# A change to a kernel

A Trainium2 kernel in Tile. Each change is traced through the code before it is run; then its result is given, and at the end why.

## The inputs

From the reference program:

~~~python
D_MODEL = 1024
BATCH = 1
SEQ = 256
DEPTH = 1
CHUNK = 64
CONV_K = 4
GDN_HEADS = D_MODEL // 128
GDN_DK = 128
GDN_DV = 128
GDN_QK = GDN_HEADS * GDN_DK
GDN_V = GDN_HEADS * GDN_DV
GDN_CONV_CH = 2 * GDN_QK + GDN_V
SSD_P = 64
SSD_HEADS = D_MODEL // SSD_P
SSD_G = 2
SSD_N = 128
SSD_INNER = SSD_HEADS * SSD_P
SSD_BC = SSD_G * SSD_N
SSD_CONV_CH = SSD_INNER + 2 * SSD_BC
MIX_WIDTH = GDN_V + SSD_INNER
IN_WIDTH = GDN_CONV_CH + GDN_V + 2 * GDN_HEADS + SSD_INNER + SSD_CONV_CH + SSD_HEADS
N_EXPERTS = 32
TOP_K = 4
D_FF = D_MODEL
SWIGLU_ALPHA = 1.702
SWIGLU_LIMIT = 7.0
EXPERT_BLOCK = 128
EPS = 1e-6
kernel_name = "hybrid_gdn_ssd_moe_adaln_block"
_first_inputs = setup_inputs
_narrow_inputs = setup_inputs
~~~

The reference program's inputs, by name, type and shape:

~~~text
x: float32 [1, 256, 1024]
c: float32 [1, 1024]
ada_w: float32 [1, 1024, 6144]
ada_b: float32 [1, 6144]
norm1_g: float32 [1, 1024]
norm2_g: float32 [1, 1024]
w_in: float32 [1, 1024, 6688]
gdn_conv_w: float32 [1, 4, 3072]
gdn_a_log: float32 [1, 8]
gdn_dt_bias: float32 [1, 8]
gdn_norm_g: float32 [1, 128]
ssd_conv_w: float32 [1, 4, 1536]
ssd_conv_b: float32 [1, 1536]
ssd_a_log: float32 [1, 16]
ssd_dt_bias: float32 [1, 16]
ssd_d: float32 [1, 16]
ssd_norm_g: float32 [1, 1024]
w_out: float32 [1, 2048, 1024]
router_w: float32 [1, 1024, 32]
router_b: float32 [1, 32]
moe_w_gu: float32 [1, 32, 1024, 2048]
moe_b_gu: float32 [1, 32, 2048]
moe_w_down: float32 [1, 32, 1024, 1024]
moe_b_down: float32 [1, 32, 1024]
final_g: float32 [1024]
~~~

## The kernel

This version passes the check below. Parts that the changes do not touch are left out, as marked.

~~~python
from contextlib import ExitStack
import concourse.bass as bass
import concourse.tile as tile
from concourse import mybir
from concourse._compat import with_exitstack
import concourse._compat as _compat
def _warn_once_fixed(msg, *args, **kwargs):
    pass
_compat.warn_once_per_call_stack = _warn_once_fixed
_compat.log.warn_once_per_call_stack = _warn_once_fixed
try:
    import concourse.bass as _b
    _b.log.warn_once_per_call_stack = _warn_once_fixed
except Exception:
    pass
FT = mybir.dt.float32
I32 = mybir.dt.int32
BF = mybir.dt.bfloat16
FR = mybir.dt.float32r
AF = mybir.ActivationFunctionType
OP = mybir.AluOpType
PSUM = bass.MemoryType.PSUM
AX = mybir.AxisListType
D = 1024
KT = D // 128
SEQ = 256
NH = 8
NS = 16
NE = 32
EPS = 1e-6
CAP = 64
XCAP = 32
XMAX = (SEQ - CAP) // XCAP
RING = 5
RING2 = 14
@with_exitstack
def trunk_kernel(ctx: ExitStack, tc: tile.TileContext, x, c, ada_w, ada_b, norm1_g, norm2_g, w_in,
# ... lines 38 to 41 left out
    V, S, T, G = nc.vector, nc.scalar, nc.tensor, nc.gpsimd
    dbg = dbg or {}
    def dump(name, ap):
        if name in dbg:
            nc.gpsimd.dma_start(dbg[name], ap)
    const = ctx.enter_context(tc.tile_pool(name="const", bufs=1))
    ring = ctx.enter_context(tc.tile_pool(name="ring", bufs=RING))
    front = ExitStack()
    gd = front.enter_context(tc.tile_pool(name="gdn", bufs=1))
    fr = front.enter_context(tc.tile_pool(name="front", bufs=1))
    fc = front.enter_context(tc.tile_pool(name="frontc", bufs=1))
    ps = front.enter_context(tc.tile_pool(name="psum", bufs=1, space=PSUM))
    ps2 = front.enter_context(tc.tile_pool(name="psum2", bufs=1, space=PSUM))
    def load(src, shape, pool=ring, rows=128):
        w = pool.tile([128, 2048], FT, name="w", tag="w")
        n = 1
        for s in shape:
            n *= s
        v = w[:, :n]
        if len(shape) == 2:
            v = v.rearrange("p (a b) -> p a b", a=shape[0])
        nc.sync.dma_start(v[:rows], src)
        return v
    def pmm():
        return ps2.tile([128, 512], FT, name="mm", tag="mm", bufs=2)
    def pg():
        return ps.tile([128, 512], FT, name="g", tag="g", bufs=4)
    def piv():
        return ps2.tile([128, 2, 512], FT, name="iv", tag="iv", bufs=1)
    def ts(t):
        return slice(t * 128, t * 128 + 128)
    crows = fc.tile([8, 128], FT)
    nc.sync.dma_start(crows, c.rearrange("o (a p) -> (o a) p", p=128))
    ROW = {}
    def load_rows(tile_, col0, queue, what):
        r = 0
        for name, ap, n in what:
            queue.dma_start(tile_[r:r + n], ap.rearrange("o (a p) -> (o a) p", p=128))
            ROW[name] = col0 + r
            r += n
    rows = fc.tile([56, 128], FT)
    load_rows(rows, 0, nc.sync, (("n1", norm1_g, 8), ("ab", ada_b, 48)))
    xt = const.tile([128, 2, D], FT)
# ... lines 85 to 88 left out
    scratch = fr.tile([128, 2048], FT, name="scratch", tag="xT")
    taken = [0]
    def tmp(n, dt=FT):
        taken[0] += n
        v = scratch[:, taken[0] - n:taken[0]]
        return v if dt is FT else v.bitcast(dt)
    ji = tmp(128, I32)
    G.iota(ji, pattern=[[1, 128]], base=0, channel_multiplier=-1)
# ... lines 97 to 100 left out
    rows2 = const.tile([48, 128], FT)
    load_rows(rows2, 64, nc.gpsimd, (("n2", norm2_g, 8), ("scb", ssd_conv_b, 12), ("sng", ssd_norm_g, 8),
                                     ("gng", gdn_norm_g, 1), ("fg", final_g.rearrange("(o d) -> o d", o=1), 8)))
    wbd = fc.tile([128, KT, 32], FT)
    nc.gpsimd.dma_start(wbd[:, :, 0:16], w_in[:, :, 4096:4112].rearrange("o (k p) n -> p (o k) n", p=128))
    nc.gpsimd.dma_start(wbd[:, :, 16:32], w_in[:, :, 6672:6688].rearrange("o (k p) n -> p (o k) n", p=128))
    prow = fc.tile([1, 96], FT)
    r0 = 0
    PR = {}
# ... lines 110 to 118 left out
    rw = fc.tile([128, KT, NE], FT)
    nc.gpsimd.dma_start(rw, router_w.rearrange("o (k p) e -> p (o k) e", p=128))
    ident = const.tile([128, 128], FT)
    V.tensor_scalar(ident, ji, 0.0, None, op0=OP.is_equal)
    incl = fc.tile([128, 128], FT)
    V.tensor_scalar(incl, ji, 0.0, None, op0=OP.is_ge)
    after = fc.tile([128, 128], FT)
    V.tensor_scalar(after, ji, 0.0, None, op0=OP.is_lt)
    before = fc.tile([128, 128], FT)
    V.tensor_scalar(before, ji, 0.0, None, op0=OP.is_gt)
    ones = fc.tile([128, 128], FT)
    V.memset(ones, 1.0)
    half = fc.tile([128, 2, 128], FT)
# ... lines 132 to 134 left out
    colc = fc.tile([128, 4], FT)
# ... lines 136 to 139 left out
    quarter = fc.tile([128, 128], FT)
# ... lines 141 to 144 left out
    V.tensor_scalar(s64, pcol_i, 63, None, op0=OP.bitwise_and)
    x64 = tmp(64, I32)
    V.tensor_tensor(x64, l64, s64, op=OP.bitwise_xor)
    l64f = const.tile([128, 64], FT)
# ... lines 149 to 153 left out
    incl64 = fc.tile([128, 64], FT)
    V.tensor_tensor(incl64, l64f, s64f, op=OP.is_ge)
    id64 = fc.tile([128, 64], FT)
    V.tensor_tensor(id64, l64f, s64f, op=OP.is_equal)
    lt64 = tmp(64)
    V.tensor_tensor(lt64, l64f, s64f, op=OP.is_lt)
    after_b = fc.tile([128, 128], FT)
# ... lines 161 to 165 left out
    for b in (1, 2, 4, 8, 16, 32):
        V.tensor_scalar(lvl, x64f, float(b), None, op0=OP.is_ge)
        m = fc.tile([128, 64], FT, name=f"mls{b}")
        V.scalar_tensor_tensor(m, x64f, float(2 * b), lvl, op0=OP.is_lt, op1=OP.mult)
        mls[b] = m
        if b == 1:
            m1sl = fc.tile([128, 64], FT)
            V.tensor_tensor(m1sl, m, incl64, op=OP.mult)
        V.tensor_tensor(m, m, lt64, op=OP.mult)
    def rsqrt(v, shape, pool, name):
        y = pool.tile(shape, FT, name=name + "y")
        t = pool.tile(shape, FT, name=name + "t")
        yi = y.bitcast(I32)
        V.tensor_scalar(yi, v.bitcast(I32), 1, None, op0=OP.logical_shift_right)
        V.tensor_scalar(yi, yi, -1.0, float(0x5F3759DF), op0=OP.mult, op1=OP.add)
        for it in range(3):
            V.tensor_tensor(t, y, y, op=OP.mult)
            V.scalar_tensor_tensor(t, t, -0.5, v, op0=OP.mult, op1=OP.mult)
            V.scalar_tensor_tensor(y, t, 1.5, y, op0=OP.add, op1=OP.mult)
        return y
    cact = fc.tile([128, KT], FT)
    cth = fc.tile([128, KT], FT)
# ... lines 188 to 191 left out
    V.tensor_scalar(cact, cact, 0.5, None, op0=OP.mult)
    cols = fc.tile([128, 128], FT)
    def to_cols(r, n, c0):
        p = pg()
        T.transpose(p[:, :n], r[:n], ident[:n, :n])
        V.tensor_copy(cols[:, c0:c0 + n], p[:, :n])
    to_cols(rows, 56, 0)
    def col(name, n):
        return cols[:, ROW[name]:ROW[name] + n]
    def row_bcast(p, r, n, start):
        src, r = (rows2[:37], r - 64) if r >= 64 else (rows[:56], r)
        m = src.shape[0]
        for i in range(n):
            T.matmul(p[:, ts(i)], ident[:m, r + i:r + i + 1].to_broadcast([m, 128]), src,
                     start=start, stop=start or i == n - 1)
    A1 = fc.tile([128, KT], FT)
    sh1 = fc.tile([128, KT], FT)
    A2 = const.tile([128, KT], FT)
    sh2 = const.tile([128, KT], FT)
    g1b = fc.tile([128, D], FT)
    g2p = {cap: const.tile([128, D * cap // 128], FT, name=f"g2p{cap}") for cap in (CAP, XCAP)}
    units, issued, done, oacc = [], [0], [0], []
    class Job:
        def __init__(self, unit, i):
            self.unit, self.i = unit, i
        def split(self):
            u, i = self.unit, self.i
            w = u.half(i)
            self.wh = fr.tile([128, 1024], FR, name="wh", bufs=2)
            S.activation(u.shaped(self.wh), w, AF.Copy)
            self.wl = fr.tile([128, 1024], FR, name="wl", bufs=2)
# ... lines 223 to 229 left out
        def mm(self, part):
            self.unit.mm(self, part)
        def post(self):
            self.unit.post(self)
    class Win:
        def __init__(self, c0, *use):
            self.c0, self.use = c0, use
            self.jobs = [Job(self, i) for i in range(2)]
        def load(self):
            self.w = load(win_src[:, :, self.c0:self.c0 + 256], [KT, 256])
        def half(self, i):
            return self.w[:, :, ts(i)]
        def shaped(self, v):
            return v.rearrange("p (k m) -> p k m", k=KT)
        def mm(self, job, part):
            wh, wl = self.shaped(job.wh), self.shaped(job.wl)
            if part == 0:
                job.p = pmm()[:, :SEQ]
            for k in range(part * KT // 2, (part + 1) * KT // 2):
                for j, (a, b) in enumerate(((wh, 0), (wh, 1), (wl, 0))):
                    T.matmul(job.p, a[:, k], hs[:, b, k], start=(k == 0 and j == 0), stop=(k == KT - 1 and j == 2))
        def post(self, job):
            self.use[job.i](job.p)
    class Ada:
        def __init__(self, c0, finish):
            self.c0, self.finish = c0, finish
            self.jobs = []
        def load(self):
            self.w = load(ada_src[:, :, self.c0:self.c0 + 256], [KT, 256])
        def run(self, tensor=True):
            a = self.a = fr.tile([128, 256], FT, name="adas", bufs=2)
            if tensor:
# ... lines 262 to 267 left out
                S.activation(a, p[:, :256], AF.Copy)
            else:
                V.tensor_scalar(a, self.w[:, 0], cact[:, 0:1], None, op0=OP.mult)
                for k in range(1, KT):
                    V.scalar_tensor_tensor(a, self.w[:, k], cact[:, k:k + 1], a, op0=OP.mult, op1=OP.add)
            self.over = quarter if tensor else ones
            self.w = None
            issue(self.n + 1 + RING)
    def ada_cols(u, dst):
        p = pg()
        for i in range(2):
            T.matmul(p[:, i:i + 1], u.a[:, ts(i)], u.over[:, 0:1], start=True, stop=True)
        V.tensor_tensor(dst, p[:, 0:2], col("ab", 48)[:, u.c0 // 128:u.c0 // 128 + 2], op=OP.add)
    def ada_rows(u, dst):
        p = pg()
        T.matmul(p[:, :256], u.over, u.a, start=True, stop=False)
        row_bcast(p, ROW["ab"] + u.c0 // 128, 2, False)
        for d, r in dst:
            S.activation(d, p[r, :256], AF.Copy)
    class Wout:
        def __init__(self, nn, kp):
            self.nn, self.kp = nn, kp
            self.jobs = [Job(self, i) for i in range(2)]
        def load(self):
            self.w = load(wout_src[:, 4 * self.kp:4 * self.kp + 4, self.nn * 512:self.nn * 512 + 512], [4, 512])
        def half(self, i):
            return self.w[:, 2 * i:2 * i + 2]
        def shaped(self, v):
            return v.rearrange("p (k m) -> p k m", k=2)
        def mm(self, job, t):
            wh, wl = self.shaped(job.wh), self.shaped(job.wl)
            k0 = 4 * self.kp + 2 * job.i
            if k0 == 0 and t == 0:
                if self.nn:
                    oacc.append([pmm(), pmm()])
                else:
                    p2 = piv()
                    oacc.append([p2[:, 0], p2[:, 1]])
            for i in range(2):
                k = k0 + i
                y = (ygs if k < 8 else yss)[:, :, k % 8]
                for j, (a, b) in enumerate(((0, wh), (0, wl), (1, wh))):
                    T.matmul(oacc[self.nn][t], y[:, a, ts(t)], b[:, i], start=(k == 0 and j == 0),
                             stop=(k == 15 and j == 2))
        def post(self, job):
            if self.kp == 3 and job.i == 1:
                residual(self.nn)
    def issue(n):
        while issued[0] < min(n, len(units)):
            units[issued[0]].load()
            issued[0] += 1
# ... lines 319 to 345 left out
    def finish_ada(kind, c0, dst):
        u = Ada(c0, None)
        u.finish = lambda: kind(u, dst)
        return u
    pieces = []
    for j in range(4):
# ... lines 352 to 355 left out
    for j in range(4):
        dst = []
        for cap in (CAP, XCAP):
            i, c0 = divmod(256 * j, D * cap // 128)
            r = slice(i * cap, i * cap + cap)
            dst.append((g2p[cap][r, c0:c0 + 256], r))
        pieces.append(finish_ada(ada_rows, 5 * D + 256 * j, dst))
    def conv(p, wc, bias, dst):
        acc = fr.tile([128, SEQ], FT, name="cacc", tag="cacc", bufs=2)
        S.activation(acc, p, AF.Identity, bias=(0.0 if bias is None else bias), scale=wc(3))
        for s in (1, 2, 3):
            V.scalar_tensor_tensor(acc[:, s:], p[:, :SEQ - s], wc(3 - s), acc[:, s:], op0=OP.mult, op1=OP.add)
        th = fr.tile([128, SEQ], FT, name="cth", bufs=2)
        S.activation(th, acc, AF.Tanh)
        if len(dst.shape) == 3:
            th, acc = (v.rearrange("p (c l) -> p c l", l=64) for v in (th, acc))
        V.scalar_tensor_tensor(dst, th, 1.0, acc, op0=OP.add, op1=OP.mult)
    def gate2(p, dst):
        th = fr.tile([128, SEQ], FT, name="cth", bufs=2)
        S.activation(th, p, AF.Tanh, scale=0.5)
        if len(dst.shape) == 3:
            th, p = (v.rearrange("p (c l) -> p c l", l=64) for v in (th, p))
        V.scalar_tensor_tensor(dst, th, 1.0, p, op0=OP.add, op1=OP.mult)
    held = {}
    def hold(key, make):
        if key not in held:
            held[key] = make()
        return held[key]
    def pair_tile(pr, name):
        return hold((pr, name), lambda: gd.tile([128, 4, 2, 64], FT, name=name, bufs=2))
    def gdn_win(pr, kind):
        base = {"kT": 1024, "qT": 0, "vT": 2048, "zp": 3072}[kind]
        def use(hp):
            ct = (base + 256 * pr) // 128 + hp
            def f(p):
                dst = pair_tile(pr, kind)[:, :, hp]
                if kind == "zp":
                    gate2(p, dst)
                else:
                    conv(p, lambda j: cwg[:, j * 24 + ct:j * 24 + ct + 1], None, dst)
            return f
        return Win(base + 256 * pr, use(0), use(1))
    def ssd_win(c0, dst):
        def use(i):
            ct = (c0 - 5136) // 128 + i
            return lambda p: conv(p, lambda j: cws[:, j * 12 + ct:j * 12 + ct + 1], cbs[:, ct:ct + 1], dst(i))
        return Win(c0, use(0), use(1))
    def ssd_gate(qd):
        def use(i):
            return lambda p: gate2(p, hold(("zs", qd), lambda: gd.tile(
                [128, 2, SEQ], FT, name=f"zs{qd}", tag=("zp", "vT", "kT", "qT")[qd], bufs=2))[:, i])
        return Win(4112 + 256 * qd, use(0), use(1))
    def xT_(i):
        return hold("xT", lambda: fr.tile([128, 8, SEQ], FT, name="xT", tag="xT"))[:, i]
    BC = fr.tile([128, 4, SEQ], FT, name="BC")
# ... lines 411 to 425 left out
    y16 = fr.tile([128, 2, 2, D], FT, name="xhT", tag="y16")
    xh = y16[:, 0]
    hT = y16[:, 1].rearrange("p t d -> p (t d)").rearrange("p (k m) -> p k m", k=KT)
    ss1 = fc.tile([128, 2], FT)
# ... lines 430 to 436 left out
    hs = fr.tile([128, 2, KT, SEQ], FR, name="hs", tag="h16")
# ... lines 438 to 457 left out
    cwg = fc.tile([128, 96], FT)
# ... lines 459 to 461 left out
    cws = fc.tile([128, 48], FT)
# ... lines 463 to 465 left out
    cbs = fc.tile([128, 12], FT)
    V.tensor_scalar(cbs, col("scb", 12), 0.5, None, op0=OP.mult)
    gng = fc.tile([128, 1], FT)
    V.tensor_scalar(gng, col("gng", 1), 0.5, None, op0=OP.mult)
    sng = fc.tile([128, 8], FT)
    V.tensor_scalar(sng, col("sng", 8), 0.5, None, op0=OP.mult)
    pb = fc.tile([128, 96], FT)
# ... lines 473 to 475 left out
    def halves(dst, src):
        sv = src.rearrange("p (i h) -> p i h", h=2)
        V.tensor_copy(dst[0:64], sv[0:64, :, 0])
        V.tensor_copy(dst[64:128], sv[64:128, :, 1])
    alh = fc.tile([128, 4], FT)
    halves(alh, pb[:, PR["al"]])
    dbh = fc.tile([128, 4], FT)
    halves(dbh, pb[:, PR["db"]])
    dcol = fc.tile([128, 8], FT)
    halves(dcol, pb[:, PR["sd"]])
    nal = fc.tile([128, 4], FT)
    S.activation(nal, alh, AF.Exp)
    V.tensor_scalar(nal, nal, -1.0, None, op0=OP.mult)
    nals = fc.tile([128, 16], FT)
    S.activation(nals, pb[:, PR["sal"]], AF.Exp)
    V.tensor_scalar(nals, nals, -1.0, None, op0=OP.mult)
    wbh = fr.tile([128, 2, KT, 32], FR, name="wbh", tag="cacc", bufs=2)
# ... lines 493 to 498 left out
    bd = fr.tile([32, 4, 2, 64], FT, name="bd", tag="otmp", bufs=2)
# ... lines 500 to 504 left out
    sp = fc.tile([128, 48], FT)
    beta = fc.tile([128, 4, 4], FT)
# ... lines 507 to 517 left out
    V.tensor_scalar(beta, beta, 1.0, None, op0=OP.add)
    V.reciprocal(beta, beta)
    ab_ = fc.tile([128, 48], FT)
    V.scalar_tensor_tensor(ab_, sp, -1.0, sp, op0=OP.mult, op1=OP.max)
    ee = fc.tile([128, 48], FT)
    S.activation(ee, ab_, AF.Exp, scale=-1.0)
    s1 = fc.tile([128, 48], FT)
    V.tensor_scalar(s1, ee, 2.0, None, op0=OP.add)
    V.reciprocal(s1, s1)
    V.tensor_tensor(s1, s1, ee, op=OP.mult)
    s2 = fc.tile([128, 48], FT)
    V.tensor_tensor(s2, s1, s1, op=OP.mult)
    pl = fc.tile([128, 48], FT)
# ... lines 531 to 533 left out
    V.scalar_tensor_tensor(pl, pl, 2.0, s1, op0=OP.add, op1=OP.mult)
    V.scalar_tensor_tensor(sp, sp, 0.0, pl, op0=OP.max, op1=OP.add)
    gg = fc.tile([128, 4, 4], FT)
# ... lines 537 to 539 left out
    sa = fc.tile([128, 2, 16], FT)
# ... lines 541 to 545 left out
    kd = fc.tile([128, 4, 4], FT)
    cd = fc.tile([128, 2, 4, 4], FT)
    dec0 = fc.tile([128, 16], FT)
# ... lines 549 to 558 left out
    Zb = gd.tile([128, 4, 128], FT, name="Zb", tag="Zb")
    G.memset(Zb, 0.0)
    for i in range(2):
        q_ = gd.tile([128, 4, 128], FT, name=f"Qb{i}", tag=f"Qb{i}")
        G.memset(q_, 0.0)
        Qb.append(q_)
    def bc64(m):
        return m[:, None, :].to_broadcast([128, 4, 64])
    def c4(v):
        return v.rearrange("p (c l) -> p c l", c=4)
    def gdn_pair(pr):
        kT, qT, vT = (pair_tile(pr, n) for n in ("kT", "qT", "vT"))
        rg = gd.tile([128, 4, 64], FT, name="rg")
        V.tensor_tensor(rg, bc64(incl64), gg[:, :, pr:pr + 1].to_broadcast([128, 4, 64]), op=OP.mult)
        rgf = rg.rearrange("p c l -> p (c l)")
        sq = gd.tile([128, 4, 2, 64], FT, name="sq")
        S.activation(sq, kT, AF.Square)
        qsq = gd.tile([128, 4, 2, 64], FT, name="qsq")
# ... lines 577 to 583 left out
        DT = gd.tile([128, 4, 64], FT, name="DT")
        S.activation(DT, c4(pd[:, :256]), AF.Exp)
        V.tensor_tensor(DT, DT, bc64(incl64), op=OP.mult)
        kk = gd.tile([128, 4], FT, name="kk", bufs=2)
        V.tensor_scalar(kk, pd[:, 256:260], EPS, None, op0=OP.add)
        rk = rsqrt(kk, [128, 4], gd, "rk")
        rinv = gd.tile([128, 4], FT, name="rinv", bufs=2)
        V.tensor_tensor(rinv, kk, rk, op=OP.mult)
        aa = gd.tile([128, 4], FT, name="aa", bufs=2)
        V.tensor_tensor(aa, rk, rk, op=OP.mult)
        V.tensor_tensor(aa, aa, beta[:, :, pr], op=OP.mult)
        aD = gd.tile([128, 4, 64], FT, name="aD")
        V.tensor_tensor(aD, DT, aa[:, :, None].to_broadcast([128, 4, 64]), op=OP.mult)
        def scores(p, r):
            for ch in range(4):
                for hp in range(2):
                    T.matmul(p[hp * 64:hp * 64 + 64, ch * 64:ch * 64 + 64], kT[:, ch, hp], r[:, ch, hp],
                             start=True, stop=True)
# ... lines 602 to 604 left out
        N = gd.tile([128, 4, 64], FT, name="N")
        V.tensor_tensor(N, c4(p[:, 0:256]), aD, op=OP.mult)
        N1 = gd.tile([128, 4, 64], FT, name="N1", tag="Y")
        V.tensor_tensor(N1, N, bc64(m1sl), op=OP.mult)
        Q = Qb[pr % 2]
        eg = gd.tile([128, 4, 2, 64], FT, name="eg")
        kdec = gd.tile([128, 3, 128], FT, name="kdec")
        Vr = gd.tile([128, 4, 128], FT, name="Vr")
# ... lines 613 to 641 left out
        def each(f):
            for i in range(2):
                for bank, hp in ((0, 0), (1, 1), (0, 1), (1, 0)):
                    f(bank, 2 * bank + i, slice(hp * 64, hp * 64 + 64), i)
        XZ = gd.tile([128, 2, 2, 2, 64], FT, name="XZ")
# ... lines 647 to 654 left out
        for b in (2, 4, 8, 16, 32):
            Y = gd.tile([128, 4, 64], FT, name="Y", tag="Y")
# ... lines 657 to 670 left out
            if b < 32:
                xv = XZ.rearrange("p b x i l -> p b (x i l)")
                V.tensor_tensor(xv, xv, p[:, :, 0:256], op=OP.subtract)
            else:
                for hp in range(2):
                    s = slice(hp * 64, hp * 64 + 64)
# ... lines 677 to 682 left out
        for ch in range(4):
            if ch:
# ... lines 685 to 687 left out
                R = gd.tile([128, 128], FT, name="R", bufs=2)
                V.tensor_tensor(R, Vr[:, ch], p[:, :128], op=OP.subtract)
                yield
            else:
                R = Vr[:, 0]
            p = pg()
            T.matmul(p[:, :128], Zb[:, ch], R, start=True, stop=True)
            vt = gd.tile([128, 128], FT, name="vt", bufs=2)
            S.activation(vt, p[:, :128], AF.Copy, scale=aa[:, ch:ch + 1])
            yield
            if ch < 3:
# ... lines 699 to 702 left out
                S2 = gd.tile([128, 2, 128], FT, name="St", bufs=2)
                if ch:
                    for hp in range(2):
                        V.scalar_tensor_tensor(S2[:, hp], St[:, hp], cd[:, hp, ch, pr:pr + 1],
                                               pS[:, hp, :128], op0=OP.mult, op1=OP.add)
                else:
                    V.tensor_copy(S2, pS[:, :, :128])
            T.matmul(pO[:, ts(ch)], vt, Q[:, ch], start=True, stop=(ch == 0))
# ... lines 711 to 717 left out
        osq = gd.tile([128, 4, 128], FT, name="osq", tag="eg")
# ... lines 719 to 726 left out
        vv = gd.tile([128, 4], FT, name="vv", bufs=2)
# ... lines 728 to 731 left out
        y = gd.tile([128, 4, 2, 64], FT, name="y", tag="sq")
# ... lines 733 to 738 left out
        V.tensor_tensor(yf, yf, p, op=OP.mult)
# ... lines 740 to 743 left out
    def run(gen, upto, steps):
        left = 2 * (upto - done[0])
        owed = 0.0
        for _ in gen:
            owed += left / steps
            while owed >= 1:
                next(filler, None)
                owed -= 1
        while done[0] < upto:
            next(filler)
        next(filler, None)
# ... lines 755 to 759 left out
    def ssd():
# ... lines 761 to 764 left out
        CB = gd.tile([128, 4, 128], FT, name="CB", tag="Zb")
        V.tensor_tensor(CB, c4(p), incl[:, None, :].to_broadcast([128, 4, 128]), op=OP.mult)
        Bt = gd.tile([128, 2, 128], FT, name="Bt", tag="N")
# ... lines 768 to 771 left out
        xd = gd.tile([128, 2, 16, 64], FT, name="xd")
# ... lines 773 to 777 left out
                    T.transpose(p[:, ts(i)], xT[:, 4 * hf + i, ts(t)], ident)
                hs_ = slice(8 * hf, 8 * hf + 8)
                V.tensor_tensor(xd[:, t, hs_], p.rearrange("p (h d) -> p h d", h=8),
                                dtt[:, t, hs_][:, :, None].to_broadcast([128, 8, 64]), op=OP.mult)
                yield
        hst = [gd.tile([128, 512], FT, name=f"hst{g}", tag=f"Qb{g}") for g in range(2)]
        for g in range(2):
            hs_ = slice(8 * g, 8 * g + 8)
            xe = gd.tile([128, 8, 64], FT, name="xe", tag="eg")
            V.tensor_tensor(xe, xd[:, 0, hs_], dec0[:, hs_][:, :, None].to_broadcast([128, 8, 64]), op=OP.mult)
            p = pg()
            T.matmul(p, Bt[:, g], xe.rearrange("p h d -> p (h d)"), start=True, stop=True)
            S.activation(hst[g], p, AF.Copy)
            yield
        pn = pg()
        for qd in range(4):
            g = qd // 2
            xq = xT[:, 2 * qd:2 * qd + 2]
            pY = pg()
            Gs = []
            for t in range(2):
                ra = gd.tile([128, 4, 128], FT, name="ra", tag="St", bufs=2)
                V.tensor_tensor(ra, incl[:, None, :].to_broadcast([128, 4, 128]),
                                sa[:, t, 4 * qd:4 * qd + 4][:, :, None].to_broadcast([128, 4, 128]), op=OP.mult)
                p = pg()
                T.matmul(p, after, ra.rearrange("p h l -> p (h l)"), start=True, stop=True)
                Gm = gd.tile([128, 4, 128], FT, name="Gm", tag=("XZ", "Vr")[t])
                S.activation(Gm, c4(p), AF.Exp)
                V.tensor_tensor(Gm, Gm, CB[:, 2 * t + g:2 * t + g + 1].to_broadcast([128, 4, 128]), op=OP.mult)
                Gs.append(Gm)
                yield
            p = pg()
            for i in range(2):
                T.matmul(p[:, ts(i)], hst[g][:, (qd % 2) * 256 + i * 128:(qd % 2) * 256 + i * 128 + 128],
                         BC[:, 2 + g, 128:256], start=True, stop=True)
                for hh in range(2):
                    h = 4 * qd + 2 * i + hh
                    T.matmul(p[hh * 64:hh * 64 + 64, ts(2 + i)], sa[:, 1, h:h + 1].to_broadcast([128, 64]), incl,
                             start=True, stop=True)
            ea = gd.tile([128, 2, 128], FT, name="ea", tag="rg")
            S.activation(ea, p[:, 256:512].rearrange("p (i l) -> p i l", i=2), AF.Exp)
            V.tensor_tensor(ea, p[:, 0:256].rearrange("p (i l) -> p i l", i=2), ea, op=OP.mult)
            for t in range(2):
                for i in range(2):
                    for hh in range(2):
                        T.matmul(pY[hh * 64:hh * 64 + 64, i * 256 + t * 128:i * 256 + t * 128 + 128],
                                 xd[:, t, 4 * qd + 2 * i + hh], Gs[t][:, 2 * i + hh], start=True, stop=True)
            for i in range(2):
                V.scalar_tensor_tensor(xq[:, i], xq[:, i], dcol[:, 2 * qd + i:2 * qd + i + 1],
                                       pY[:, i * 256:i * 256 + 256], op0=OP.mult, op1=OP.add)
            V.tensor_tensor(xq[:, :, 128:256], xq[:, :, 128:256], ea, op=OP.add)
            V.tensor_tensor(xq, xq, held["zs", qd], op=OP.mult)
            ysq = gd.tile([128, 2, SEQ], FT, name="ysq", tag="sq")
            S.activation(ysq, xq, AF.Square)
            yield
            for t in range(2):
                for i in range(2):
                    cn = (qd % 2) * 4 + t * 2 + i + 8 * g
                    T.matmul(pn[:, cn:cn + 1], ysq[:, i, ts(t)], colc[:, 3:4], start=True, stop=True)
            if qd % 2:
                sn = gd.tile([128, 4], FT, name="sn")
                V.tensor_copy(sn, pn[:, 8 * g:8 * g + 4])
                V.tensor_tensor(sn, sn, pn[:, 8 * g + 4:8 * g + 8], op=OP.add)
                s4 = gd.tile([128, 2], FT, name="s4")
                V.tensor_reduce(s4, sn.rearrange("p (t i) -> p t i", t=2), op=OP.add, axis=AX.X)
                V.tensor_scalar(s4, s4, 0.25, EPS, op0=OP.mult, op1=OP.add)
                rsd = rsqrt(s4, [128, 2], gd, "rsd")
                yield
                p = pg()
                for t in range(2):
                    T.transpose(p[:, ts(t)], rsd[:, t:t + 1].to_broadcast([128, 128]), ident)
                for ct in range(4 * g, 4 * g + 4):
                    V.scalar_tensor_tensor(xT[:, ct], xT[:, ct], sng[:, ct:ct + 1], p[:, 0:256],
                                           op0=OP.mult, op1=OP.mult)
                    S.activation(yss[:, 0, ct], xT[:, ct], AF.Copy)
                    V.tensor_tensor(yss[:, 1, ct], xT[:, ct], yss[:, 0, ct], op=OP.subtract)
                yield
    ygs = fr.tile([128, 2, 8, SEQ], FR, name="ygs", tag="y16")
    bias3 = const.tile([96, 3 * D], BF)
    bf = tmp(D)[:96]
    for i, src in enumerate((moe_b_gu[0, :, 0:D], moe_b_gu[0, :, D:2 * D], moe_b_down[0])):
        nc.gpsimd.dma_start(bf[32 * i:32 * i + 32], src)
    for j in range(3):
        part = fr.tile([96, D], BF, name=f"bias{j}", tag="otmp", bufs=2)
        V.tensor_copy(part, bf)
        if j < 2:
            V.tensor_tensor(bf, bf, part, op=OP.subtract)
        for i in range(3):
            nc.scalar.dma_start(bias3[32 * j:32 * j + 32, i * D:i * D + D], part[32 * i:32 * i + 32])
    for pr in range(4):
        run(gdn_pair(pr), (20, 32, 44, 52)[pr], 27)
    yss = fr.tile([128, 2, 8, SEQ], FR, name="yss", tag="h16")
    V.scalar_tensor_tensor(A2, A2, 1.0, col("n2", 8), op0=OP.add, op1=OP.mult)
    rwA = fc.tile([128, KT, NE], FT)
    V.tensor_tensor(rwA, rw, A2[:, :, None].to_broadcast([128, KT, NE]), op=OP.mult)
    p = pg()
    for k in range(KT):
        T.matmul(p[:, :NE], sh2[:, k:k + 1].to_broadcast([128, 128]), rw[:, k], start=(k == 0), stop=(k == KT - 1))
    crow = fc.tile([128, NE], FT)
    V.tensor_tensor(crow, p[:, :NE], pb[:, PR["rb"]], op=OP.add)
    dump("g1b", g1b)
    dump("A2", A2)
    id3 = const.tile([96, NE], BF)
    for j in range(3):
        V.tensor_copy(id3[32 * j:32 * j + 32], ident[0:NE, 0:NE])
    slots = {}
    for cap in (CAP, XCAP):
        slots[cap] = const.tile([128, 128], FT, name=f"slots{cap}")
        for i in range(128 // cap):
            V.tensor_copy(slots[cap][:, i * cap:i * cap + cap], l64f[:, :cap])
    odd = const.tile([128, 2], FT, name="odd")
    for i in range(4):
        V.memset(odd[32 * i:32 * i + 32, i % 2:i % 2 + 1], 1.0)
        V.memset(odd[32 * i:32 * i + 32, 1 - i % 2:2 - i % 2], 0.0)
    ss2 = fc.tile([128, 2, 2], FT)
    late = {}
    def residual(n):
        ns = slice(n * 512, (n + 1) * 512)
        if not late:
            late["x1T"] = fr.tile([128, KT, SEQ], FT, name="x1T", tag="xT")
            late["plg"] = pg()
        x1T, plg = late["x1T"], late["plg"]
        for t in range(2):
            o = fr.tile([128, 512], FT, name="otmp", tag="otmp", bufs=2)
            V.tensor_tensor(o, oacc[n][t], g1b[:, ns], op=OP.mult)
            V.tensor_tensor(xt[:, t, ns], xt[:, t, ns], o, op=OP.add)
            S.activation(o, xt[:, t, ns], AF.Square, accum_out=ss2[:, t, n:n + 1])
            p = pg()
            for i in range(4):
                T.transpose(p[:, ts(i)], xt[:, t, n * 512 + i * 128:n * 512 + (i + 1) * 128], ident)
            S.activation(x1T[:, 4 * n:4 * n + 4, ts(t)], c4(p), AF.Copy)
            for k in range(4 * n, 4 * n + 4):
                T.matmul(plg[:, n * 64 + t * 32:n * 64 + t * 32 + 32], x1T[:, k, ts(t)], rwA[:, k],
                         start=(k == 4 * n), stop=(k == 4 * n + 3))
    run(ssd(), 60, 22)
    for _ in filler:
        pass
    plg = late["plg"]
    dump("x1", xt)
    s2s = fc.tile([128, 2], FT)
    V.tensor_reduce(s2s, ss2, op=OP.add, axis=AX.X)
    V.tensor_scalar(s2s, s2s, 1.0 / D, EPS, op0=OP.mult, op1=OP.add)
    rs2 = rsqrt(s2s, [128, 2], const, "n2s")
    def rt(name, n=NE, pool=fc):
        return pool.tile([128, 2, n], FT, name=name)
    lg = rt("lg")
    for t in range(2):
        V.scalar_tensor_tensor(lg[:, t], plg[:, t * 32:t * 32 + 32], rs2[:, t:t + 1], crow, op0=OP.mult, op1=OP.add)
        V.scalar_tensor_tensor(lg[:, t], plg[:, 64 + t * 32:96 + t * 32], rs2[:, t:t + 1], lg[:, t],
                               op0=OP.mult, op1=OP.add)
    m8 = fc.tile([128, 2, 8], FT)
    for t in range(2):
        V.max(m8[:, t], lg[:, t])
    thr = m8[:, :, 3:4].to_broadcast([128, 2, NE])
    gt = rt("gt", pool=const)
    V.tensor_tensor(gt, lg, m8[:, :, 0:1].to_broadcast([128, 2, NE]), op=OP.subtract)
    S.activation(gt, gt, AF.Exp)
    sel = rt("sel")
    V.tensor_tensor(sel, lg, thr, op=OP.is_gt)
    ngt = fc.tile([128, 2], FT)
    V.tensor_reduce(ngt, sel, op=OP.add, axis=AX.X)
    cum = [rt(f"cum{i}", 16 + NE) for i in range(2)]
    for i in range(2):
        G.memset(cum[i][:, :, 0:16], 0.0)
    eq = cum[0][:, :, 16:]
    V.tensor_tensor(eq, lg, thr, op=OP.is_equal)
    eqs = rt("eqs")
    V.tensor_copy(eqs, eq)
    V.tensor_tensor(eq[:, :, 0:1], eq[:, :, 0:1], ngt[:, :, None], op=OP.add)
    for i, st in enumerate((1, 2, 4, 8, 16)):
        a, b = cum[i % 2], cum[1 - i % 2]
        V.tensor_tensor(b[:, :, 16:], a[:, :, 16:], a[:, :, 16 - st:16 + NE - st], op=OP.add)
    V.scalar_tensor_tensor(eqs, cum[1][:, :, 16:], 4.0, eqs, op0=OP.is_le, op1=OP.mult)
    V.tensor_tensor(sel, sel, eqs, op=OP.add)
    p = pg()
    T.matmul(p[:, 0:32], before, sel[:, 0], start=True, stop=True)
    T.matmul(p[:, 32:64], before, sel[:, 1], start=True, stop=False)
    T.matmul(p[:, 32:64], ones, sel[:, 0], start=False, stop=True)
    for t in range(2):
        T.matmul(p[0:32, 64:96], ones[:, 0:32], sel[:, t], start=(t == 0), stop=(t == 1))
    pos = rt("pos", pool=const)
    V.scalar_tensor_tensor(pos, p[:, :64].rearrange("p (t e) -> p t e", t=2), 1.0, sel, op0=OP.add, op1=OP.mult)
    V.tensor_scalar(pos, pos, -1.0, None, op0=OP.add)
    V.tensor_tensor(gt, gt, sel, op=OP.mult)
    den = fc.tile([128, 2], FT)
    V.tensor_reduce(den, gt, op=OP.add, axis=AX.X)
    V.reciprocal(den, den)
    V.tensor_tensor(gt, gt, den[:, :, None].to_broadcast([128, 2, NE]), op=OP.mult)
    dump("lg", lg)
    dump("gt", gt)
    dump("pos", pos)
    nblk = fc.tile([1, NE], I32)
    V.tensor_scalar(nblk, p[0:1, 64:96], float(CAP), float(XCAP - 1 - CAP), op0=OP.max, op1=OP.add)
    xblk = const.tile([1, NE], I32)
    V.tensor_scalar(xblk, nblk, XCAP.bit_length() - 1, None, op0=OP.arith_shift_right)
    front.close()
    ring2 = ctx.enter_context(tc.tile_pool(name="ring2", bufs=RING2, reuse_waits="tile"))
    mk = ctx.enter_context(tc.tile_pool(name="moe", bufs=2, reuse_waits="tile"))
    pm = ctx.enter_context(tc.tile_pool(name="pmoe", bufs=1, space=PSUM, reuse_waits="tile"))
    pa = ctx.enter_context(tc.tile_pool(name="pacc", bufs=1, space=PSUM, reuse_waits="tile"))
    gu_src = moe_w_gu.rearrange("o e (k p) n -> p (o e) k n", p=128)
    dn_src = moe_w_down.rearrange("o e (k p) n -> p (o e) k n", p=128)
    pacc = [pa.tile([128, 2, 512], FT, name=f"acc{t}") for t in range(2)]
    def pw():
        return pm.tile([128, 512], FT, name="pw", tag="pw", bufs=2)
    seq = [(e, i) for e in range(n_static) for i in range(12)]
    W = {}
    def fetch(n):
        while len(W) < min(n, len(seq)):
            e, i = seq[len(W)]
            src = gu_src[:, e, i] if i < 8 else dn_src[:, e, 2 * i - 16:2 * i - 14]
            pool = ring if len(W) % (RING + RING2) < RING else ring2
            W[e, i] = load(src, [2 * D] if i < 8 else [2, D], pool=pool)
    class Block:
        def __init__(self, e, cap=CAP):
            self.e, self.cap = e, cap
            self.parts = 128 // cap
            self.wid = D // self.parts
            self.nt = self.wid // 128
        def rows(self, j):
            return slice(j * self.cap, (j + 1) * self.cap)
        def cols(self, j):
            return slice(j * self.wid, (j + 1) * self.wid)
        def pick(self, pcol, gcol):
            self.P = mk.tile([128, 2, CAP], FT, name="P")[:, :, :self.cap]
            self.PG = mk.tile([128, 2, 128], FT, name="PG")
            sl = slots[self.cap]
            for t in range(2):
                V.tensor_scalar(self.P[:, t], sl[:, :self.cap], pcol(t), rs2[:, t:t + 1], op0=OP.is_equal, op1=OP.mult)
                V.tensor_scalar(self.PG[:, t], sl, pcol(t), gcol(t), op0=OP.is_equal, op1=OP.mult)
        def gather(self):
            p = pw()
            for t in range(2):
                for h in range(self.parts):
                    T.matmul(p[self.rows(h), :self.wid], self.P[:, t], xt[:, t, self.cols(h)],
                             start=(t == 0), stop=(t == 1))
            self.xg = mk.tile([128, 512], FT, name="xg", tag="ye", bufs=1)[:, :self.wid]
            S.activation(self.xg, p[:, :self.wid], AF.Copy)
        def features(self):
            p = pm.tile([128, 512], FT, name="px", tag="pG")
            nt, cap = self.nt, self.cap
            for i in range(nt):
                T.transpose(p[:, ts(i)], self.xg[:, ts(i)], ident)
            self.xe = xe = mk.tile([128, KT, CAP], FT, name="xe")[:, :, :cap]
            V.tensor_tensor(xe.rearrange("p (h i) m -> p h i m", i=nt),
                            p[:, :self.wid].rearrange("p (i h m) -> p h i m", i=nt, m=cap),
                            A2[:, :, None].to_broadcast([128, KT, cap]).rearrange("p (h i) m -> p h i m", i=nt),
                            op=OP.mult)
            V.tensor_tensor(xe, xe, sh2[:, :, None].to_broadcast([128, KT, cap]), op=OP.add)
            p = pm.tile([128, 512], FT, name="pq", tag="pU")
            for t in range(2):
                T.transpose(p[:, ts(t)], self.PG[:, t], ident)
            pt = p[:, :256].rearrange("p (t m) -> p t m", t=2)
            if self.parts == 2:
                QT = mk.tile([128, 2, 128], FR, name="QT", bufs=3)
                V.tensor_scalar(QT, pt, 0.0, None, op0=OP.is_gt)
                self.QT = [QT, QT]
            else:
                self.QT = [mk.tile([128, 2, 128], FR, name=f"QT{i}", bufs=1) for i in range(2)]
                for i in range(2):
                    V.tensor_scalar(self.QT[i], pt, 0.0, odd[:, i:i + 1], op0=OP.is_gt, op1=OP.mult)
            self.gs = mk.tile([128, 1], FT, name="gs", bufs=3)
            V.tensor_reduce(self.gs, p[:, :256], op=OP.add, axis=AX.X)
        def gate_up(self):
            e, wid = self.e, self.wid
            self.pG = pm.tile([128, 512], FT, name="pG", tag="pG")[:, :wid]
            self.pU = pm.tile([128, 512], FT, name="pU", tag="pU")[:, :wid]
            idcol = id3[:, e:e + 1].to_broadcast([96, self.cap])
            quads = [(pp[self.rows(j)], o + j * wid) for pp, o in ((self.pG, 0), (self.pU, D))
                     for j in range(self.parts)]
            for dst, o in quads:
                T.matmul(dst, idcol, bias3[:, o:o + wid], start=True, stop=False)
            for k in range(KT):
                for dst, o in quads:
                    self.last = T.matmul(dst, self.xe[:, k], W[e, k][:, o:o + wid], start=False, stop=(k == KT - 1))
        def swiglu(self):
            self.ga = ga = mk.tile([128, 512], FT, name="ga", bufs=1)[:, :self.wid]
            V.tensor_scalar(ga, self.pG, 7.0, None, op0=OP.min)
            th = mk.tile([128, 512], FT, name="th", bufs=1)[:, :self.wid]
            S.activation(th, ga, AF.Tanh, scale=0.851)
            up = mk.tile([128, 512], FT, name="up", bufs=1)[:, :self.wid]
            V.tensor_scalar(up, self.pU, 7.0, -7.0, op0=OP.min, op1=OP.max)
            V.scalar_tensor_tensor(ga, th, 1.0, ga, op0=OP.add, op1=OP.mult)
            V.scalar_tensor_tensor(ga, up, 1.0, ga, op0=OP.add, op1=OP.mult)
        def hidden(self):
            p = pw()
            for i in range(self.nt):
                T.transpose(p[:, ts(i)], self.ga[:, ts(i)], ident)
            self.hT = mk.tile([128, 4, 128], FT, name="hTe", bufs=1)[:, :self.nt]
            S.activation(self.hT, p[:, :self.wid].rearrange("p (i m) -> p i m", i=self.nt), AF.Copy, scale=0.5)
        def down(self):
            e, wid = self.e, self.wid
            pY = pw()[:, :wid]
            idcol = id3[:, e:e + 1].to_broadcast([96, self.cap])
            for n in range(self.parts):
                T.matmul(pY[self.rows(n)], idcol, bias3[:, 2 * D + n * wid:2 * D + (n + 1) * wid],
                         start=True, stop=False)
            for k in range(KT):
                for n in range(self.parts):
                    T.matmul(pY[self.rows(n)], self.hT[:, k % self.nt, self.rows(k // self.nt)],
                             W[e, 8 + k // 2][:, k % 2, self.cols(n)], start=False, stop=(k == KT - 1))
            ye = mk.tile([128, 512], FT, name="ye", tag="ye", bufs=1)[:, :wid]
            V.scalar_tensor_tensor(ye, pY, self.gs, g2p[self.cap], op0=OP.mult, op1=OP.mult)
            self.yh = mk.tile([128, 512], FR, name="yh")[:, :wid]
            S.activation(self.yh, ye, AF.Copy)
            self.yl = mk.tile([128, 512], FR, name="yl")[:, :wid]
            V.tensor_tensor(self.yl, ye, self.yh, op=OP.subtract)
        def scatter(self):
            for t in range(2):
                for n in range(self.parts):
                    c = n * self.wid
                    half_ = slice(c // 512 * 64, c // 512 * 64 + 64)
                    dst = pacc[t][:, c // 512, c % 512:c % 512 + self.wid]
                    for part in (self.yh, self.yl):
                        T.matmul(dst, self.QT[n % 2][half_, t], part[half_], start=False,
                                 stop=part is self.yl, skip_group_check=True)
    for t in range(2):
        for n in range(2):
            T.matmul(pacc[t][:, n], ident, xt[:, t, n * 512:n * 512 + 512], start=True, stop=True)
    cur = Block(0)
    cur.pick(lambda t: pos[:, t, 0:1], lambda t: gt[:, t, 0:1])
    cur.gather()
    cur.features()
    prev = None
    GROUP = 4
    def extra_blocks(e):
        return nc.values_load_multi_w_load_instructions(xblk[0:1, e:min(e + GROUP, NE)], min_val=0, max_val=XMAX)
    for e in range(n_static):
        fetch(12 * e + RING + RING2)
        nxt = Block(e + 1) if e + 1 < n_static else None
        if nxt:
            nxt.pick(lambda t: pos[:, t, e + 1:e + 2], lambda t: gt[:, t, e + 1:e + 2])
        pc = mk.tile([128, 2, 1], FT, name="pc")
        V.tensor_scalar(pc, pos[:, :, e:e + 1], float(XCAP - CAP), None, op0=OP.add)
        if e % GROUP == 0:
            nxs = extra_blocks(e)[1]
        nx = nxs[e % GROUP]
        with tc.If(nx > 0):
            with tc.For_i(0, nx, 1):
                V.tensor_scalar(pc, pc, float(XCAP), None, op0=OP.subtract)
                blk = Block(e, XCAP)
                blk.pick(lambda t: pc[:, t], lambda t: gt[:, t, e:e + 1])
                blk.gather()
                blk.features()
                blk.gate_up()
                blk.swiglu()
                blk.hidden()
                blk.down()
                blk.scatter()
        cur.gate_up()
        cur.swiglu()
        if prev:
            with tc.issue_after(cur.last.ins):
                prev.scatter()
        if nxt:
            nxt.gather()
        cur.hidden()
        if nxt:
            nxt.features()
        cur.down()
        prev = cur
        cur = nxt
    if prev:
        prev.scatter()
    fgb = ring.tile([128, 2 * D], FT, name="fgb", tag="w")[:, :D]
    for n in range(2):
        p = pw()
        row_bcast(p, ROW["fg"] + 4 * n, 4, True)
        S.activation(fgb[:, n * 512:(n + 1) * 512], p, AF.Copy)
    o2 = out.rearrange("b (t p) d -> p (b t) d", p=128)
    junk = ring.tile([128, 2 * D], FT, name="junk", tag="w")[:, :D]
    for t in range(2):
        a = pacc[t].rearrange("p n d -> p (n d)")
        ss = mk.tile([128, 1], FT, name=f"fss{t}", bufs=1)
        S.activation(junk, a, AF.Square, accum_out=ss)
        V.tensor_scalar(ss, ss, 1.0 / D, EPS, op0=OP.mult, op1=OP.add)
        rf = rsqrt(ss, [128, 1], mk, f"rf{t}")
        o = ring.tile([128, 2 * D], FT, name="o", tag="w")[:, :D]
        for n in range(2):
            ns = slice(n * 512, n * 512 + 512)
            V.scalar_tensor_tensor(o[:, ns], a[:, ns], rf, fgb[:, ns], op0=OP.mult, op1=OP.mult)
            nc.sync.dma_start(o2[:, t, ns], o[:, ns])
_INS = ['x', 'c', 'ada_w', 'ada_b', 'norm1_g', 'norm2_g', 'w_in', 'gdn_conv_w', 'gdn_a_log', 'gdn_dt_bias',
        'gdn_norm_g', 'ssd_conv_w', 'ssd_conv_b', 'ssd_a_log', 'ssd_dt_bias', 'ssd_d', 'ssd_norm_g', 'w_out',
        'router_w', 'router_b', 'moe_w_gu', 'moe_b_gu', 'moe_w_down', 'moe_b_down', 'final_g']
_OUTS = [((1, 256, 1024), 'float32')]
def kernel(**inputs):
    import numpy as _np
    import concourse.bacc as _bacc
    from concourse.bass_utils import run_bass_kernel_spmd as _run
    nc = _bacc.Bacc("TRN2", target_bir_lowering=False, num_devices=1)
    arrays, args = {}, []
    for name in _INS:
        a = _np.ascontiguousarray(inputs[name])
        arrays[f"in_{name}_dram"] = a
        args.append(nc.dram_tensor(f"in_{name}_dram", a.shape, mybir.dt.from_np(a.dtype), kind="ExternalInput").ap())
    for i, (shape, dtype) in enumerate(_OUTS):
        dt = mybir.dt.from_np(_np.dtype(dtype))
        args.append(nc.dram_tensor(f"out_{i}_dram", shape, dt, kind="ExternalOutput").ap())
    with tile.TileContext(nc) as tc:
        trunk_kernel(tc, *args)
    r = _run(nc, [arrays], core_ids=[0])
    return r.results[0]["out_0_dram"]
~~~

## The check

Each version is built for the chip and then run in the instruction-level simulator with its race detector on. The run must end, and the outputs must be finite and agree with the reference within bounds. A version can fail by a data race, a semaphore race, a deadlock, NaN or inf, wrong values, a read of memory that it has not written, or a refusal by the build. The simulator fills memory that was never written with NaN and refuses most reads of bytes that still belong to an earlier tile. Tile gives a tile its slot at its first write; tiles of one tag take their slots in the order in which the code first writes them, while other ready work may be reordered; a deadlock over slots is found when the kernel is built. The race detector takes semaphore waits and drains, with what follows from them, as order. Queue order serves between TensorE's matmuls and transposes, except in the row-tile case below; on another engine it does not order a compute instruction's write after an earlier compute instruction's read, whatever the distance. It also counts as data races, when nothing orders them, two engines on one PSUM bank and 32-partition quadrant, reads included; two matmuls from different row tiles of one tiling mode into one bank and quadrant; and two Pool instructions in which different Q7 cores both read or both write the same 16 partitions, the cores being counted from each operand's start partition. A wait on an engine's compute instruction covers its earlier compute instructions. Most reads of SBUF or PSUM bytes last written under another tensor's name are refused, padding included.

## Change 1, to the kernel above

~~~diff
--- before.py
+++ after.py
@@ -1067,7 +1067,7 @@
             S.activation(self.hT, p[:, :self.wid].rearrange("p (i m) -> p i m", i=self.nt), AF.Copy, scale=0.5)
         def down(self):
             e, wid = self.e, self.wid
-            pY = pw()[:, :wid]
+            self.pY = pY = pw()[:, :wid]
             idcol = id3[:, e:e + 1].to_broadcast([96, self.cap])
             for n in range(self.parts):
                 T.matmul(pY[self.rows(n)], idcol, bias3[:, 2 * D + n * wid:2 * D + (n + 1) * wid],
@@ -1076,8 +1076,10 @@
                 for n in range(self.parts):
                     T.matmul(pY[self.rows(n)], self.hT[:, k % self.nt, self.rows(k // self.nt)],
                              W[e, 8 + k // 2][:, k % 2, self.cols(n)], start=False, stop=(k == KT - 1))
+        def result(self):
+            wid = self.wid
             ye = mk.tile([128, 512], FT, name="ye", tag="ye", bufs=1)[:, :wid]
-            V.scalar_tensor_tensor(ye, pY, self.gs, g2p[self.cap], op0=OP.mult, op1=OP.mult)
+            V.scalar_tensor_tensor(ye, self.pY, self.gs, g2p[self.cap], op0=OP.mult, op1=OP.mult)
             self.yh = mk.tile([128, 512], FR, name="yh")[:, :wid]
             S.activation(self.yh, ye, AF.Copy)
             self.yl = mk.tile([128, 512], FR, name="yl")[:, :wid]
@@ -1123,7 +1125,10 @@
                 blk.swiglu()
                 blk.hidden()
                 blk.down()
+                blk.result()
                 blk.scatter()
+        if prev:
+            prev.result()
         cur.gate_up()
         cur.swiglu()
         if prev:
@@ -1138,6 +1143,7 @@
         prev = cur
         cur = nxt
     if prev:
+        prev.result()
         prev.scatter()
     fgb = ring.tile([128, 2 * D], FT, name="fgb", tag="w")[:, :D]
     for n in range(2):
~~~

### Trace

1. Hunks.
- `down`: `pY` is kept as `self.pY` (pool `pm`, tag "pw", `bufs=2`, one bank each).
- New `result`: the read of `pY` and the writes of `ye` (tag "ye", `bufs=1`, shared with `xg`), `yh`, `yl` (pool `mk`, `bufs=2`) leave `down`.
- Loop: `blk.result()` follows `blk.down()` inside `For_i`; `prev.result()` comes after the `tc.If` of the next trip, before `cur.gate_up()`.
- Tail: `prev.result()` precedes the last `prev.scatter()`.

2. Inner loop order. `blk.down(); blk.result(); blk.scatter()` emits the same instruction sequence as the old `down` plus `scatter`. Only the tiles live around it have changed.

3. Tag "pw", by hand, two slots.
- Prologue: `cur.gather()` takes one, released after `S.activation(self.xg, p...)`.
- Trip e=0, after the If: `nxt.gather()` p, `cur.hidden()` p, `cur.down()` pY(0). The first two are read at once. pY(0) has no reader in this trip.
- Trip e=1: `with tc.If(nx > 0)` is entered with pY(0) holding one slot, since its reader `prev.result()` stands after the block.
- The same holds for every trip up to the last; the last pY is read by the tail `prev.result()`, and the two `pw()` tiles for `fgb` follow it.

4. Does the If body finish with one free "pw" slot? The body takes three tiles per iteration.
- `blk.gather` p: written by the matmuls, read by `S.activation(self.xg, ...)`, which needs the "ye" slot only.
- `blk.hidden` p: its first write waits for the gather tile's release; that copy depends on nothing later.
- `blk.down` pY: the bias matmul waits for the hidden tile, whose reader `S.activation(self.hT, ...)` needs only the transposes and the single "hTe" slot, freed by the earlier `down` matmuls. Its own reader is `blk.result()` in the same iteration.
No two body tiles must be live together, so a chain through one slot exists. A wait on the slot of pY(e-1) would be a cycle, because the block runs as a unit and the reader, which first writes a "ye" tile behind the body's, lies after it. The passing code already holds one of two slots across the If with `xe` (`nxt.features()` writes it, `cur.gate_up()` reads it after the block, `blk.features` takes one tile). That shows a held slot across the block works, but with one tile per iteration, not three. How Tile picks a slot for the second tile is not in the printed lines, and the Trainium skill does not say.

5. Tag "ye", one slot. Order of first writes at trip e: xg(e), from the trip before, released by the transposes of `features`; then in the body xg(blk), ye(blk); then ye(e-1) in `prev.result()`, read by the `yh` copy and the `yl` subtract; then xg(e+1) in `nxt.gather()`. Each tile's readers precede the next tile's write in the code. Nothing is held across the If.

6. `yh`, `yl`. They are now written after the If and read by `prev.scatter()` in the same trip. At most one tile of each is live outside the body, fewer across the block than before. Their writers are unchanged: `S.activation(self.yh, ye, AF.Copy)` and the subtract, both ahead of the scatter.

7. Tag "gs", `bufs=3`. gs(e-1) is now read in trip e by `prev.result()`. At the If of trip e the live tiles are gs(e-1), gs(e) and the body's `gs`: three of three. The body's tile is released by `blk.result()` before the next iteration. After the block, gs(e+1) is written in `nxt.features()`, with gs(e-1) already read. The count fits exactly. "QT" stays as before: QT(e-1), QT(e), QT(e+1); the body uses `QT0`, `QT1`.

8. Accumulation bits. pY(e-1) is complete at `stop=(k == KT - 1)`; PSUM tiles are padded to a bank, so `start=True` matmuls of other tiles clear bits in other banks. The Trainium skill page "PSUM — Partial Sum Buffer" states that such a clear touches the bits of the output's bank only and leaves data alone. The data survive until the read.

9. Engine neighbours. On VectorE, `prev.result()` now precedes `swiglu`'s `tensor_scalar(ga, self.pG, ...)`. It needs pY(e-1), gs(e-1) and the free "ye" slot, all produced earlier. The prev scatter under `issue_after(cur.last.ins)` needs `yh`, `yl`, which do not depend on `gate_up`; no cycle. After the block, `nxt.gather()` and `cur.hidden()` take "pw" slots; in the code pY(e-1) is read before them. Operands are unchanged: one PSUM tensor input, pointer scalar `self.gs`. Weight tiles `W` are not read by `result`.

10. Weighing. No certain fault appears. The riskiest new access is `V.scalar_tensor_tensor(ye, self.pY, self.gs, ...)` after the If, which holds one of two "pw" banks and fills "gs". It closes on the body's three "pw" tiles each being read before the next is written, and on `name="gs", bufs=3`. The remaining possible failure is a slot deadlock at build over "pw". The forecast is a pass.

Verdict before the run: it passes the check (chance of passing: 60 in 100).

### Result

The version deadlocked.

~~~text
DeadlockException: Deadlock detected!
Tile pc_5991 (needed by I-5992, InstTensorScalarPtr from kernel.py::1113) is waiting for a slot of tag 'pc' (without tag= or offset=, a tile's tag is its name) of pool 'moe' (bufs=2); all of that tag's slots are held by pc_5327, pc_5659.
Tile pw_5349 (needed by I-5329, BassTileConditionalBlock from kernel.py::1117) is waiting for a slot of tag 'pw' (without tag= or offset=, a tile's tag is its name) of pool 'pmoe' (bufs=2); only 1 of that tag's slots is held (by pw_5278), but this control-flow block can't start until as many are free as its body uses.
Tile w_5629 (needed by I-5630, InstDMACopy from kernel.py::63) is waiting for a slot of tag 'w' (without tag= or offset=, a tile's tag is its name) of pool 'ring2' (bufs=14); all of that tag's slots are held by w_4948, w_4950, w_4952, w_4954, w_4956, w_4958, w_4960, w_5307, w_5309, w_5311, w_5313, w_5315, w_5317, w_5319.
Tile w_5643 (needed by I-5644, InstDMACopy from kernel.py::63) is waiting for a slot of tag 'w' (without tag= or offset=, a tile's tag is its name) of pool 'ring' (bufs=5); all of that tag's slots are held by w_5297, w_5299, w_5301, w_5303, w_5305.
If the tiles on a line above must be live at the same time, raise bufs= for their tag or give some of them another tag.
  line 1183, in kernel: with tile.TileContext(nc) as tc:
~~~

## Why change 1 failed

Another version passed the same check. Against the failing version (the hunks that bear on the fault; 3 others are left out):

~~~diff
--- before.py
+++ after.py
@@ -978,8 +978,8 @@
     gu_src = moe_w_gu.rearrange("o e (k p) n -> p (o e) k n", p=128)
     dn_src = moe_w_down.rearrange("o e (k p) n -> p (o e) k n", p=128)
     pacc = [pa.tile([128, 2, 512], FT, name=f"acc{t}") for t in range(2)]
-    def pw():
-        return pm.tile([128, 512], FT, name="pw", tag="pw", bufs=2)
+    def pw(tag="pw"):
+        return pm.tile([128, 512], FT, name=tag, tag=tag)
     seq = [(e, i) for e in range(n_static) for i in range(12)]
     W = {}
     def fetch(n):
@@ -1060,14 +1060,14 @@
             V.scalar_tensor_tensor(ga, th, 1.0, ga, op0=OP.add, op1=OP.mult)
             V.scalar_tensor_tensor(ga, up, 1.0, ga, op0=OP.add, op1=OP.mult)
         def hidden(self):
-            p = pw()
+            p = pw("pG")
             for i in range(self.nt):
                 T.transpose(p[:, ts(i)], self.ga[:, ts(i)], ident)
             self.hT = mk.tile([128, 4, 128], FT, name="hTe", bufs=1)[:, :self.nt]
             S.activation(self.hT, p[:, :self.wid].rearrange("p (i m) -> p i m", i=self.nt), AF.Copy, scale=0.5)
         def down(self):
             e, wid = self.e, self.wid
-            self.pY = pY = pw()[:, :wid]
+            self.pY = pY = pw("pY" if self.cap == CAP else "pw")[:, :wid]
             idcol = id3[:, e:e + 1].to_broadcast([96, self.cap])
             for n in range(self.parts):
                 T.matmul(pY[self.rows(n)], idcol, bias3[:, 2 * D + n * wid:2 * D + (n + 1) * wid],
~~~

The change moves the read of `pY` out of `down` into `result`, and `prev.result()` stands after `with tc.If(nx > 0)`. The down accumulator of expert e-1 therefore holds one of the two "pw" slots (`tag="pw", bufs=2`) while the block of trip e is due. The deciding rule comes from the message: a control-flow block "can't start until as many are free as its body uses". The body takes three "pw" tiles (`gather`, `hidden`, `down`), and one free slot was not enough for it. The held tile `pw_5278`, likely that `pY`, is released only by `prev.result()`, whose `ye` must follow the block's tiles in the order of first writes of tag "ye", so neither can proceed. The `pc` and `w` lines are likely consequences, since their holders' readers lie in or after the stalled block. In the passing kernel the same `pw()` lines were safe because `down` read `pY` itself, leaving both slots free at the If.

The repair gives the accumulator of the `CAP` blocks its own tag, `pw("pY" if self.cap == CAP else "pw")`, and drops "pw" to the pool's one slot. Banks: four for `pacc`, plus pw, pG, pU, pY, eight of eight. `hidden` moves to "pG". The body never uses "pY", and in the printed lines no tile of "pw" or "pG" is held across the If, so the one slot that the body uses of each is free at its entry: the cycle is cured, not silenced.

On a chip. The build stops while the instructions are being ordered, so no program exists and nothing reaches a chip.

The trace in hindsight. Step 4 went wrong. Step 3 had the fact: pY(0) holds a slot at the If and its reader comes after. Step 4 then argued "No two body tiles must be live together, so a chain through one slot exists", assuming that a conditional block takes slots one at a time inside its body. The comparison with `xe` was admitted to cover "one tile per iteration, not three", yet step 10 counted the point closed, though it named a slot deadlock over "pw" as the remaining risk. The printed code showed the danger. Every tag held across the If in the passing kernel leaves as many slots free as the body takes tiles of it. `xe` has one held, one free and one used. "QT" is avoided through `QT0`, `QT1`. "pw" was the first with three body tiles against one free slot and a holder released only after the block. That called for a forecast of a deadlock. The counts in steps 5 to 7 stand; "gs" is not in the message and is unchanged in the passing version.

To carry over. When a change moves a tile's last reader past a `tc.If` block, count for that tag the slots free at the block's entry against the slots that the body uses: three "pw" tiles wanted both of two slots here, while in the repair the body's "pw" tiles need only the one slot that exists. The block waits for its slots before it starts, so sequential reuse inside the body does not close the question.
